# A change to a kernel

A Trainium2 kernel in raw Bass. Each change is traced through the code before it is run; then its result is given, and at the end why.

## The inputs

From the reference program:

~~~python
D_MODEL = 1024
BATCH = 1
SEQ = 2048
DEPTH = 1
DEC_BATCH = 8
DEC_SEQ = 1
PAST_LEN = 16384
PAGE_SIZE = 128
MIX_DIM = D_MODEL
CONV_DIM = MIX_DIM // 2
CONV_W = 3
MLSTM_DIM = MIX_DIM - CONV_DIM
MLSTM_HEADS = 4
MLSTM_DQK = MLSTM_DIM // MLSTM_HEADS
MLSTM_DV = MLSTM_DIM // MLSTM_HEADS
MLSTM_CHUNK = 64
N_MEM = 256
X_HEADS = 4
X_HEAD_DIM = D_MODEL // X_HEADS
D_FF = -(-8 * D_MODEL // (3 * 256)) * 256
IN_DIM = 3 * CONV_DIM + 4 * MLSTM_DIM + 2 * MLSTM_HEADS
EPS = 1e-6
kernel_name = 'hymba_conv_mlstm_memxattn_step'
_drawn_inputs = setup_inputs
def setup_inputs(seed: int = 0) -> dict:
    key = jax.random.key(seed)
    ks = jax.random.split(key, 32)
    nrm = jax.random.normal
    f = jnp.float32
    b_in = 0.02 * nrm(ks[10], (DEPTH, IN_DIM), f)
    b_in = b_in.at[:, -MLSTM_HEADS:].add(jnp.linspace(3.0, 6.0, MLSTM_HEADS, dtype=f))
    return {
        'x_prompt': nrm(ks[0], (BATCH, SEQ, D_MODEL), f),
        'x_sample': nrm(ks[1], (DEC_BATCH, DEC_SEQ, D_MODEL), f),
        'mem_prompt': nrm(ks[2], (BATCH, N_MEM, D_MODEL), f),
        'state_conv': nrm(ks[3], (DEPTH, DEC_BATCH, CONV_W - 1, CONV_DIM), f),
        'state_mlstm_C': 0.3 * nrm(ks[4], (DEPTH, DEC_BATCH, MLSTM_HEADS, MLSTM_DV, MLSTM_DQK), f),
        'state_mlstm_n': 0.3 * nrm(ks[5], (DEPTH, DEC_BATCH, MLSTM_HEADS, MLSTM_DQK), f),
        'state_mlstm_m': nrm(ks[6], (DEPTH, DEC_BATCH, MLSTM_HEADS), f),
        'cache_mem_k': nrm(ks[7], (DEPTH, DEC_BATCH, N_MEM, X_HEADS, X_HEAD_DIM), f),
        'cache_mem_v': nrm(ks[8], (DEPTH, DEC_BATCH, N_MEM, X_HEADS, X_HEAD_DIM), f),
        'g_mix': 1.0 + 0.02 * nrm(ks[9], (DEPTH, D_MODEL), f),
        'w_in': nrm(ks[11], (DEPTH, D_MODEL, IN_DIM), f) * D_MODEL ** -0.5,
        'b_in': b_in,
        'conv_w': nrm(ks[12], (DEPTH, CONV_W, CONV_DIM), f) * CONV_W ** -0.5,
        'g_mh': 1.0 + 0.02 * nrm(ks[13], (DEPTH, MLSTM_DIM), f),
        'w_out': nrm(ks[14], (DEPTH, MIX_DIM, D_MODEL), f) * MIX_DIM ** -0.5,
        'g_cross': 1.0 + 0.02 * nrm(ks[15], (DEPTH, D_MODEL), f),
        'g_mem': 1.0 + 0.02 * nrm(ks[16], (DEPTH, D_MODEL), f),
        'w_xq': nrm(ks[17], (DEPTH, D_MODEL, X_HEADS * X_HEAD_DIM), f) * D_MODEL ** -0.5,
        'w_xkv': nrm(ks[18], (DEPTH, D_MODEL, 2 * X_HEADS * X_HEAD_DIM), f) * D_MODEL ** -0.5,
        'w_xo': nrm(ks[19], (DEPTH, X_HEADS * X_HEAD_DIM, D_MODEL), f) * (X_HEADS * X_HEAD_DIM) ** -0.5,
        'g_ffn': 1.0 + 0.02 * nrm(ks[20], (DEPTH, D_MODEL), f),
        'w_gu': nrm(ks[21], (DEPTH, D_MODEL, 2 * D_FF), f) * D_MODEL ** -0.5,
        'w_down': nrm(ks[22], (DEPTH, D_FF, D_MODEL), f) * D_FF ** -0.5,
        'g_final': 1.0 + 0.02 * nrm(ks[23], (D_MODEL,), f),
    }
def setup_inputs(seed=0):
    import zlib
    import numpy as np
    out = dict(_drawn_inputs(seed))
    spreads = {}
    factors = {'g_mh': 8.0, 'g_cross': 8.0, 'g_mem': 2.854, 'g_ffn': 4.813, 'g_final': 2.893}
    for name, (base, spread) in spreads.items():
        noise = np.random.default_rng([zlib.crc32(name.encode()), seed]).standard_normal(out[name].shape)
        drawn = base * np.exp(spread * noise) if base else spread * noise
        out[name] = __import__('jax').numpy.asarray(drawn.astype(out[name].dtype))
    for name, factor in factors.items():
        out[name] = (out[name] * factor).astype(out[name].dtype)
    return out
~~~

## The kernel

This version passes the check below. Parts that the changes do not touch are left out, as marked.

~~~python
from contextlib import ExitStack
import numpy as np
import concourse.bass as bass
from concourse import mybir
F32 = mybir.dt.float32
F32R = mybir.dt.float32r
ALU = mybir.AluOpType
ACT = mybir.ActivationFunctionType
AX = mybir.AxisListType
P = 128
D = 1024
KT = D // P
SEQ = 2048
NDEC = 8
BLOCKS = 4
TOK = SEQ // BLOCKS
DEC = NDEC // BLOCKS
W = TOK + DEC
GROUPS = [(0, 258), (258, W - 258)]
HEADS = 4
NMEM = 256
MT = NMEM // P
CHUNK = 128
CH = TOK // CHUNK
FF = 2816
FFG = [8, 7, 7]
EPS = 1e-6
KSCALE = P ** -0.5
XSCALE = 256 ** -0.5
MASKED = -1e30
G_KV = 16
O_GATE = 0
O_HEAD = 2
PER_HEAD = 7
O_OUT = O_HEAD + HEADS * PER_HEAD
O_XQ = O_OUT + KT
O_XO = O_XQ + KT
O_FF = []
_o = O_XO + KT
for _n in FFG:
    O_FF.append(_o)
    _o += 2 * _n + KT
G_BLK = _o
G_ALL = G_KV + BLOCKS * G_BLK
C_BIN = 0
C_NBO = 28
C_BK = 32
C_GI, C_GF = 36, 37
C_CW = 38
C_GMH = 50
C_GMIX, C_GCROSS, C_GMEM, C_GFFN, C_GFIN = 54, 62, 70, 78, 86
C_EPS = 94
NCST = 96
STEPS = {"v_gate": 14, "v_head": 28, "v_att": 12}
class Steps:
    def __init__(self, eng, sem, base, name, per):
        self.eng, self.sem, self.base, self.n, self.name, self.per = eng, sem, base, 0, name, per
    def __call__(self, ins):
        ins.then_inc(self.sem, 1)
        self.n += 1
    def settle(self):
        self.eng.wait_ge(self.sem, self.base + self.n)
    def end(self):
        if self.per != self.n:
            raise ValueError(f"{self.name}: {self.n} steps, declared {self.per}")
class Gemm:
    def __init__(self, half, k=0):
        self.half, self.k = half + k // 2, k % 2
    def at(self, k):
        return Gemm(self.half, self.k + k)
    @property
    def slot(self):
        return self.k
    @property
    def twice(self):
        return self.half * 4 + 2 * self.k
def trunk(nc, x_blk, mem_x, w_kv, w_st, cst_d, mats_d, st_conv, st_c, st_n, st_m, kc_d, vc_d,
          y, o_pconv, o_pc, o_pm, o_mk, o_mv, o_sconv, o_sc, o_sn, o_sm, rows_d):
    with ExitStack() as ctx:
        def sb(name, shape, dt=F32):
            return ctx.enter_context(nc.sbuf_tensor(name, shape, dt))
        def sem(name):
            return ctx.enter_context(nc.semaphore(name))
        def one(ap):
            return ap.rearrange("o p c -> (o p) c")
# ... lines 86 to 118 left out
        def cut(which, n, reset_to=None):
            if reset_to is not None:
                cursor[which] = reset_to
            a = cursor[which]
            cursor[which] = a + n
            t = big if which == "big" else work
            return t[:, a:a + n]
        qf, kf, vf, of = (cut("big", W) for _ in range(4))
# ... lines 127 to 144 left out
        hraw = cut("work", W)
        hsq = cut("work", W)
# ... lines 147 to 167 left out
        gb = ctx.enter_context(nc.psum_tensor("gb", [P, 4, 512], F32))
        ta = ctx.enter_context(nc.psum_tensor("ta", [P, 2, 512], F32))
        tb = ctx.enter_context(nc.psum_tensor("tb", [P, 512], F32))
        td = ctx.enter_context(nc.psum_tensor("td", [P, 512], F32))
        def sems(names):
            return [sem(n) for n in names.split()]
        cst_loaded, memx_loaded, xnext_loaded, x_loaded, set_up = sems(
# ... lines 175 to 179 left out
        ssq_done, ln_done, r_done = sems("ssq_done ln_done r_done")
        v_gate, v_head, v_att, v_dec, v_ffn = sems("v_gate v_head v_att v_dec v_ffn")
        a_gate, a_head = sems("a_gate a_head")
        gate_i, ls_done, rows_pre, rows_exp, rows_stored = sems("gate_i ls_done rows_pre rows_exp rows_stored")
        bc_loaded, bc_used, c_loaded, n_loaded, st_stored = sems("bc_loaded bc_used c_loaded n_loaded st_stored")
        bias_done, acol_t, acol_done, e_pre, e_done = sems("bias_done acol_t acol_done e_pre e_done")
        t_done, ktv_done, w_done, vs_done, qg_done = sems("t_done ktv_done w_done vs_done qg_done")
        n_done, nd_evac, state_done = sems("n_done nd_evac state_done")
        td_done, dk_done, dvs_done, dupd_done, dstate_done, dn_done, dnd_evac = sems(
            "td_done dk_done dvs_done dupd_done dstate_done dn_done dnd_evac")
        h_done, hsq_done, hn_done, hr_done, sig_pre = sems("h_done hsq_done hn_done hr_done sig_pre")
        conv_bias, yc_done, yh_done, y_hi, y_lo = sems("conv_bias yc_done yh_done y_hi y_lo")
        cache_loaded, kvh_done, s_done, mx_done, exp_done, p_done, pt_done, pt_evac = sems(
            "cache_loaded kvh_done s_done mx_done exp_done p_done pt_done pt_evac")
        pv_done, o_hi, o_lo, qd_done, do_hi, do_lo = sems("pv_done o_hi o_lo qd_done do_hi do_lo")
        ds_done, ds_evac, dst_done, dmx_done, dexp_done, dp_done, dpt_done, dpt_evac, dpv_done = sems(
            "ds_done ds_evac dst_done dmx_done dexp_done dp_done dpt_done dpt_evac dpv_done")
        dp_seen = sem("dp_seen")
        e_ffn, h_ffn, hid_hi, hid_lo = sems("e_ffn h_ffn hid_hi hid_lo")
        y_ready, y_stored, out_stored, vt_done, vt_evac, kv_stored = sems(
            "y_ready y_stored out_stored vt_done vt_evac kv_stored")
        m_stored, mdec_loaded, cvin_loaded, cv_stored = sems("m_stored mdec_loaded cvin_loaded cv_stored")
        def g_head(b, j, u):
            return Gemm(b * (G_BLK // 2) + j * PER_HEAD + (G_KV + O_HEAD) // 2, u * PER_HEAD)
        def g_blk(b, off, j=0):
            return Gemm(b * (G_BLK // 2) + j + (G_KV + off) // 2)
        def read_out(eng, g):
            eng.wait_ge(evacuated, g.twice + 6)
        def tile(t, e, n=1):
            return t[:, bass.ds(e, 1), :].rearrange("p o c -> p (o c)")
# ... lines 210 to 230 left out
        def _(pool):
            with pool.Fori(0, G_ALL // 2 + 1, 1) as j:
                for i in range(2):
                    pool.wait_ge(w_hi_done, j * 2 + i + 1)
                    pool.tensor_tensor(w_lo[:, i, :], w_raw[:, i, :], w_hi[:, i, :].bitcast(F32),
                                       ALU.subtract).then_inc(w_lo_done, 1)
        @block.tensor
        def _(pe):
# ... lines 239 to 249 left out
            def gemm(g, hi, lo, kts=KT, kwait=None, after=(None, None)):
                pe.wait_ge(w_lo_done, g.half * 2 + g.k + 1)
                for n, (col, wd) in enumerate(GROUPS):
                    group(g, n, col, wd, hi, lo, kts, kwait)
                    if after[n]:
                        after[n]()
            def sumsq(acc, banks, width=W):
                parts = GROUPS if width == W else [(0, width)]
                for bank, (col, wd) in zip(banks, parts):
                    mm = pe.matmul(bank[:, 0:wd], ones, acc[:, col:col + wd], start=True, stop=True)
                mm.then_inc(ssq_done, 1)
# ... lines 261 to 280 left out
            with pe.Fori(0, BLOCKS, 1) as b:
# ... lines 282 to 286 left out
                with pe.Fori(0, 2, 1) as j:
                    for u in range(2):
                        hd = b * 4 + j * 2 + u
                        def acols():
                            pe.wait_ge(rows_pre, b + 1)
                            pe.wait_ge(hr_done, hd + 1)
                            for c in range(CH):
                                t = pe.transpose(td[:, c * P:(c + 1) * P], a_row[:, c * P:(c + 1) * P], ident)
                            t.then_inc(acol_t, 1)
                        def t_part(c):
                            bank = ta[:, c % 2, :]
                            if c == 0:
                                pe.wait_ge(bias_done, hd * 3 + 3)
                            if c >= 2:
                                pe.wait_ge(ktv_done, hd * CH + (c - 1))
# ... lines 302 to 324 left out
                        def tdec():
                            pe.wait_ge(ktv_done, hd * CH + 3)
                            pe.wait_ge(w_done, hd * CH + 3)
                            for i in range(DEC):
                                pe.transpose(ta[0:1, 0, i * 256:i * 256 + P], kf[:, TOK + i:TOK + i + 1], ident)
                                t = pe.transpose(ta[0:1, 0, i * 256 + P:i * 256 + 2 * P],
                                                 vf[:, TOK + i:TOK + i + 1], ident)
                            t.then_inc(td_done, 1)
                        def dupd():
                            pe.wait_ge(dvs_done, hd + 1)
                            pe.wait_ge(acol_done, hd + 1)
                            for i in range(DEC):
                                mm = pe.matmul(td[:, i * 256:(i + 1) * 256], dk[0:1, i, 0:P], dvs[0:1, i, :],
                                               start=True, stop=True)
                            mm.then_inc(dupd_done, 1)
                        def dnum():
                            pe.wait_ge(dstate_done, hd + 1)
                            pe.wait_ge(state_done, hd * 5 + 5)
                            for i in range(DEC):
                                q1 = qf[:, TOK + i:TOK + i + 1]
                                pe.matmul(tb[:, i:i + 1], ds_dec[:, i, 0:P], q1, start=True, stop=True)
                                mm = pe.matmul(tb[:, DEC + i:DEC + i + 1], ds_dec[:, i, P:2 * P], q1,
                                               start=True, stop=True)
                            mm.then_inc(dn_done, 1)
                        def hnorm():
                            pe.wait_ge(hsq_done, hd * 2 + 2)
                            pe.wait_ge(dnd_evac, hd + 1)
                            pe.matmul(td[:, 0:GROUPS[0][1]], ones, hsq[:, 0:GROUPS[0][1]], start=True, stop=True)
                            pe.matmul(tb[:, 0:GROUPS[1][1]], ones, hsq[:, GROUPS[1][0]:W],
                                      start=True, stop=True).then_inc(hn_done, 1)
                        g = g_head(b, j, u)
                        for i in range(3):
# ... lines 357 to 383 left out
                    def ptrans(hd, ts):
                        for t in ts:
                            pe.wait_ge(p_done, hd * 4 + (t + 1))
                            if t >= 2:
                                pe.wait_ge(pt_evac, hd * 4 + (t - 1))
                            for mt in range(MT):
                                m = pe.transpose((tb, td)[t % 2][:, mt * P:(mt + 1) * P],
                                                 prob[:, t, mt * P:(mt + 1) * P], ident)
                            m.then_inc(pt_done, 1)
                    def pv(hd):
                        pe.wait_ge(pt_evac, hd * 4 + 4)
                        for dt, bank in enumerate((td[:, :], ta[:, 0, :])):
                            for mt in range(MT):
                                mm = pe.matmul(bank, vh[:, mt, dt * P:(dt + 1) * P], prob_t[:, mt, :],
                                               start=(mt == 0), stop=(mt == MT - 1))
                            mm.then_inc(pv_done, 1)
# ... lines 400 to 463 left out
        def _(act):
            act.preload_act_table_set("natural_log_exp_and_others")
            def w_high(g):
                s = g.slot
                act.wait_ge(w_loaded[s], g.half * 16 + 32)
                act.wait_ge(group_done, g.twice + 2)
                act.activation(w_hi[:, s, :], w_raw[:, s, :], ACT.Copy).then_inc(w_hi_done, 1)
            def col(c):
                return cst[:, c:c + 1]
            def dyn(c, e):
                return cst[:, bass.ds(e + c, 1)]
            def rnorm(r, banks, index, width=W):
                act.wait_ge(ssq_done, index + 1)
                parts = GROUPS if width == W else [(0, width)]
                for bank, (c, wd) in zip(banks, parts):
                    a = act.activation(lnt[:, c:c + wd], bank[:, 0:wd], ACT.Ln, scale=1.0 / D, bias=col(C_EPS))
                a.then_inc(ln_done, 1)
                act.wait_ge(ln_done, index + 1)
                act.activation(r[:, 0:width], lnt[:, 0:width], ACT.Exp, scale=-0.5).then_inc(r_done, 1)
            act.wait_ge(cst_loaded, 32)
            act.wait_ge(memx_loaded, 16)
            for k in range(KT):
                act.activation(xn_hi[:, k, 0:NMEM], memx[:, k, :], ACT.Copy, scale=col(C_GMEM + k)).then_inc(mix_hi, 1)
                act.wait_ge(mix_acc, k + 1)
                act.activation(sq_mix[:, 0:NMEM], memx[:, k, :], ACT.Square).then_inc(mix_sq, 1)
            for i in range(2):
                act.wait_ge(w_loaded[i], 16)
# ... lines 491 to 507 left out
            for k in range(KT):
                act.activation(xn_hi[:, k, :], x_next[:, k, :], ACT.Copy, scale=col(C_GMIX + k)).then_inc(mix_hi, 1)
                act.wait_ge(mix_acc, 9 + k + 1)
                act.activation(sq_mix[:], x_next[:, k, :], ACT.Square).then_inc(mix_sq, 1)
            act.wait_ge(kv_stored, 32)
            with act.Fori(0, BLOCKS, 1) as b:
# ... lines 514 to 519 left out
                read_out(act, g)
                act.activation(gi, gi, ACT.Identity, bias=col(C_GI)).then_inc(gate_i, 1)
                w_high(g.at(1))
                read_out(act, g.at(1))
# ... lines 524 to 529 left out
                st.settle()
                act.activation(gt1, gt1, ACT.Ln, bias=1.0).then_inc(ls_done, 1)
                st.end()
                act.wait_ge(rows_pre, b + 1)
                act.activation(rows[:, W:2 * W + DEC], rows[:, W:2 * W + DEC], ACT.Exp)
                act.activation(rows[:, 2 * W + DEC:], rows[:, 2 * W + DEC:], ACT.Exp, scale=-1.0).then_inc(rows_exp, 1)
                act.wait_ge(rows_exp, b + 1)
                act.dma_start(rows_d, rows[0:P:32, :]).then_inc(rows_stored, 16)
                act.dma_start(one(o_sm[bass.ds(b, 1)]), m_deco[:]).then_inc(m_stored, 16)
                act.wait_ge(y_stored, b * 16 + 16)
                act.dma_start(x[:], one(x_blk[bass.ds(b, 1)]).rearrange("p (k c) -> p k c", k=KT)).then_inc(x_loaded, 16)
                act.wait_ge(rows_stored, b * 16 + 16)
                with act.Fori(0, 2, 1) as j:
                    for u in range(2):
                        h = j * 2 + u
                        hd = b * 4 + j * 2 + u
                        g = g_head(b, j, u)
                        act.wait_ge(bc_used, hd + 1)
                        act.dma_start(bc, rows_d[bass.ds(h, 1), :].to_broadcast([P, 3 * W + DEC])).then_inc(bc_loaded, 16)
                        act.wait_ge(st_stored, hd * 32 + 32)
                        act.dma_start(ds_dec[:, :, 0:P], one(st_c[bass.ds(hd, 1)]).rearrange("p (s c) -> p s c", s=DEC)).then_inc(c_loaded, 16)
                        act.dma_start(n_dec, one(st_n[bass.ds(hd, 1)])).then_inc(n_loaded, 16)
                        w_high(g.at(0))
                        read_out(act, g.at(0))
                        act.activation(qf, qf, ACT.Identity, bias=dyn(C_BIN + u * 7, j * 14)).then_inc(bias_done, 1)
                        w_high(g.at(1))
                        read_out(act, g.at(1))
                        act.activation(kf, kf, ACT.Identity, scale=KSCALE, bias=dyn(C_BK + u, j * 2)).then_inc(bias_done, 1)
                        w_high(g.at(2))
                        read_out(act, g.at(2))
                        act.activation(vf, vf, ACT.Identity, bias=dyn(C_BIN + u * 7 + 2, j * 14)).then_inc(bias_done, 1)
                        act.wait_ge(acol_t, hd + 1)
                        act.activation(a_col.rearrange("p c h -> p (c h)"),
                                       td[:, :].rearrange("p (i r) -> p i r", r=32)[:, :, 0], ACT.Copy).then_inc(acol_done, 1)
                        act.wait_ge(acol_done, hd + 1)
                        act.wait_ge(e_pre, hd + 1)
                        for c in range(CH):
                            act.activation(emat[:, c * P:(c + 1) * P], emat[:, c * P:(c + 1) * P], ACT.Exp,
                                           bias=a_col[:, c, bass.ds(h, 1)]).then_inc(e_done, 1)
                        w_high(g.at(3))
                        def ktv_evac(c):
                            act.wait_ge(t_done, hd * CH + (c + 1))
                            if c >= 2:
                                act.wait_ge(n_done, hd * CH + (c - 1))
                            act.activation(ktv[:, c % 2, 0:2 * P], ta[:, c % 2, 0:2 * P], ACT.Copy).then_inc(ktv_done, 1)
                        def nd(c):
                            act.wait_ge(n_done, hd * CH + (c + 1))
                            act.activation(numden[:, :, c * P:(c + 1) * P],
                                           tb[:, 0:2 * P].rearrange("p (a c) -> p a c", a=2), ACT.Copy).then_inc(nd_evac, 1)
                        ktv_evac(0)
                        ktv_evac(1)
                        read_out(act, g.at(3))
                        act.activation(of, of, ACT.Exp, scale=-1.0, bias=dyn(C_NBO + u, j * 2)).then_inc(sig_pre, 1)
                        nd(0)
                        ktv_evac(2)
                        w_high(g.at(4))
                        read_out(act, g.at(4))
                        act.activation(cgb, cgb, ACT.Identity, bias=dyn(C_BIN + u * 7 + 4, j * 14)).then_inc(conv_bias, 1)
                        nd(1)
                        ktv_evac(3)
                        nd(2)
                        act.wait_ge(td_done, hd + 1)
                        act.activation(dk[0:1, :, 0:2 * P], ta[0:1, 0, :].rearrange("p (s c) -> p s c", s=DEC),
                                       ACT.Copy).then_inc(dk_done, 1)
                        w_high(g.at(5))
                        read_out(act, g.at(5))
                        act.activation(cgc, cgc, ACT.Identity, bias=dyn(C_BIN + u * 7 + 5, j * 14)).then_inc(conv_bias, 1)
                        nd(3)
                        act.wait_ge(h_done, hd * 3 + 1)
                        act.activation(hsq[:, 0:3 * P], hraw[:, 0:3 * P], ACT.Square).then_inc(hsq_done, 1)
                        act.wait_ge(dn_done, hd + 1)
                        act.activation(numden[:, :, TOK:W], tb[:, 0:2 * DEC].rearrange("p (a c) -> p a c", a=2),
                                       ACT.Copy).then_inc(dnd_evac, 1)
                        act.wait_ge(h_done, hd * 3 + 3)
                        act.activation(hsq[:, 3 * P:W], hraw[:, 3 * P:W], ACT.Square).then_inc(hsq_done, 1)
                        w_high(g.at(6))
                        read_out(act, g.at(6))
                        act.activation(chc, chc, ACT.Identity, bias=dyn(C_BIN + u * 7 + 6, j * 14)).then_inc(conv_bias, 1)
                        act.wait_ge(hn_done, hd + 1)
                        for bank, (c, wd) in zip((td, tb), GROUPS):
                            a = act.activation(hr[:, c:c + wd], bank[:, 0:wd], ACT.Ln, scale=1.0 / P, bias=col(C_EPS))
                        a.then_inc(a_head, 1)
                        act.wait_ge(a_head, hd + 1)
                        act.activation(hr, hr, ACT.Exp, scale=-0.5).then_inc(hr_done, 1)
                        act.wait_ge(yc_done, hd + 1)
                        act.activation(tile(act_hi, h), yc, ACT.Copy).then_inc(y_hi, 1)
                        act.wait_ge(yh_done, hd + 1)
                        act.activation(tile(act_hi, h + 4), hraw, ACT.Copy).then_inc(y_hi, 1)
                        act.dma_start(one(o_sc[bass.ds(hd, 1)]).rearrange("p (s c) -> p s c", s=DEC), ds_dec[:, :, 0:P]).then_inc(st_stored, 16)
                        act.dma_start(one(o_sn[bass.ds(hd, 1)]), n_dec).then_inc(st_stored, 16)
                act.wait_ge(y_lo, b * 8 + 8)
                act.dma_start(one(o_sconv[bass.ds(b, 1)]), cv_out[:].rearrange("p a b c -> p (a b c)")).then_inc(cv_stored, 16)
                act.dma_start(kc, one(kc_d[bass.ds(b, 1)]).rearrange("p (i m) -> p i m", m=NMEM)).then_inc(cache_loaded, 16)
                act.dma_start(vc, one(vc_d[bass.ds(b, 1)]).rearrange("p (i d) -> p i d", d=D)).then_inc(cache_loaded, 16)
                def res_tile(g, e, use, gain):
                    act.wait_ge(res_acc, b * 27 + e + (use * 9 + 1))
                    read_out(act, g)
                    if gain is not None:
                        act.activation(tile(xn_hi, e), tile(x, e), ACT.Copy, scale=dyn(gain, e)).then_inc(res_hi, 1)
                    act.activation(sq_res[:], tile(x, e), ACT.Square).then_inc(res_sq, 1)
                with act.Fori(0, KT // 2, 1) as j:
                    for i in range(2):
                        g = g_blk(b, O_OUT, j).at(i)
                        w_high(g)
                        res_tile(g, j * 2 + i, 0, C_GCROSS)
                rnorm(r_res, (ta[:, 0, :], ta[:, 1, :]), b * 4 + 2)
                act.wait_ge(st_stored, b * (32 * HEADS) + 32 * (HEADS + 1))
                with act.Fori(0, 2, 1) as j:
                    def kv_head(hd, h):
                        act.wait_ge(o_lo, hd * 2 + 1)
                        act.activation(kh, mem_kt[:, bass.ds(h * 2, 2), :], ACT.Copy)
                        act.activation(vh, mem_v[:, :, bass.ds(h * 256, 256)], ACT.Copy).then_inc(kvh_done, 1)
                    def soft(hd):
                        for t in range(4):
                            act.wait_ge(mx_done, hd * 2 + (t // 2 + 1))
                            act.activation(prob[:, t, :], ta[:, t // 2, (t % 2) * 256:(t % 2) * 256 + 256], ACT.Exp,
                                           scale=XSCALE, bias=mx[:, t, 1:2], accum_out=mx[:, t, 2:3]).then_inc(exp_done, 1)
                    def pt(hd):
                        for t in range(4):
                            act.wait_ge(pt_done, hd * 4 + (t + 1))
                            act.activation(prob_t[:, :, t * P:(t + 1) * P],
                                           (tb, td)[t % 2][:, 0:256].rearrange("p (m c) -> p m c", m=MT),
                                           ACT.Copy).then_inc(pt_evac, 1)
                    def out_high(hd, h):
                        for dt, bank in enumerate((td[:, :], ta[:, 0, :])):
                            act.wait_ge(pv_done, hd * 2 + (dt + 1))
                            act.activation(act_hi[:, bass.ds(h * 2 + dt, 1), 0:TOK].rearrange("p o c -> p (o c)"), bank,
                                           ACT.Copy).then_inc(o_hi, 1)
                    h0 = j * 2
                    hd0 = b * 4 + j * 2
                    g = g_blk(b, O_XQ, j * 2)
                    w_high(g.at(0))
                    w_high(g.at(1))
                    kv_head(hd0, h0)
                    soft(hd0)
                    w_high(g.at(2))
                    pt(hd0)
                    w_high(g.at(3))
                    out_high(hd0, h0)
                    kv_head(hd0 + 1, h0 + 1)
# ... lines 670 to 689 left out
                for gr, size in enumerate(FFG):
                    with act.Fori(0, size, 1) as f:
                        g = g_blk(b, O_FF[gr], f)
                        w_high(g)
                        read_out(act, g)
                        act.activation(et, gt, ACT.Exp, scale=-1.0).then_inc(e_ffn, 1)
                        w_high(g.at(1))
                        act.wait_ge(h_ffn, b * 22 + f + (fo + 1))
# ... lines 698 to 701 left out
                    with act.Fori(0, KT // 2, 1) as j:
                        for i in range(2):
                            g = g_blk(b, O_FF[gr] + 2 * size, j).at(i)
                            w_high(g)
                            if gr == len(FFG) - 1:
                                e = j * 2 + i
                                res_tile(g, e, 2, None)
                                act.wait_ge(mix_acc, b * 9 + e + 19)
                                act.activation(tile(xn_hi, e), tile(x_next, e), ACT.Copy, scale=dyn(C_GMIX, e)).then_inc(mix_hi, 1)
                                act.activation(sq_mix[:], tile(x_next, e), ACT.Square).then_inc(mix_sq, 1)
                rnorm(r_res, (ta[:, 0, :], ta[:, 1, :]), b * 4 + 4)
                act.wait_ge(y_ready, b * 8 + 8)
# ... lines 714 to 725 left out
        def _(v):
            def col(c):
                return cst[:, c:c + 1]
            def dyn(c, e):
                return cst[:, bass.ds(e + c, 1)]
            v.sem_inc(evacuated, 4)
            for s, n in ((hr_done, 1), (o_lo, 1), (bc_used, 1), (y_stored, 16), (m_stored, 16), (cv_stored, 16),
                         (st_stored, 32)):
                v.sem_inc(s, n)
            v.memset(acc_mix[:], 0.0).then_inc(mix_acc, 1)
            for t, val in ((d0[:], 0.0), (state[:], 0.0), (carry[:], 0.0), (m_st[:], 0.0)):
                v.memset(t, val).then_inc(set_up, 1)
            v.wait_ge(cst_loaded, 32)
            nbias = [(C_NBO + h, C_BIN + 7 * h + 3, -1.0) for h in range(HEADS)]
            nbias += [(C_BK + h, C_BIN + 7 * h + 1, KSCALE) for h in range(HEADS)]
            for dst, src, f in nbias:
                v.tensor_scalar(col(dst), col(src), f, None, ALU.mult).then_inc(set_up, 1)
            v.wait_ge(set_up, 4 + len(nbias))
            def prep(src, k, gain, hi, lo, hi_sem, hi_count, lo_sem):
                v.wait_ge(hi_sem, hi_count)
                v.scalar_tensor_tensor(out=lo, in0=src, scalar=gain, in1=hi, op0=ALU.mult,
                                       op1=ALU.subtract).then_inc(lo_sem, 1)
            def add_sq(acc, sq, sq_sem, count, acc_sem, acc_count, width=W):
                v.wait_ge(sq_sem, count)
                v.wait_ge(acc_sem, acc_count)
                v.tensor_tensor(acc[:, 0:width], acc[:, 0:width], sq[:, 0:width], ALU.add).then_inc(acc_sem, 1)
            v.wait_ge(memx_loaded, 16)
            for k in range(KT):
# ... lines 754 to 770 left out
            def evac_one(g, n, f):
                v.wait_ge(group_done, g.twice + (n + 1))
                c, wd = GROUPS[n]
                f(slice(c, c + wd), gb[:, 2 * g.slot + n, 0:wd]).then_inc(evacuated, 1)
            def evac(g, f):
                for n in range(2):
                    evac_one(g, n, f)
            def scaled(dst, r):
                return lambda c, ps: v.tensor_tensor(dst[:, c], ps, r[:, c], ALU.mult)
            with v.Fori(0, BLOCKS, 1) as b:
                st = Steps(v, v_gate, b * STEPS["v_gate"], "v_gate", STEPS["v_gate"])
# ... lines 782 to 809 left out
                v.tensor_tensor(rows[:, W:W + TOK].rearrange("p (c l) -> p c l", c=CH),
                                m_st[:, 0:CH].rearrange("p (c o) -> p c o", o=1).to_broadcast([P, CH, P]),
                                rows[:, 0:TOK].rearrange("p (c l) -> p c l", c=CH), ALU.subtract).then_inc(rows_pre, 1)
                v.wait_ge(rows_pre, b + 1)
                st(v.tensor_copy(m_st[:, 0:1], m_st[:, CH:CH + 1]))
                st.end()
                with v.Fori(0, 2, 1) as j:
                    for u in range(2):
# ... lines 818 to 821 left out
                        st = Steps(v, v_head, hd * per, "v_head", per)
# ... lines 823 to 826 left out
                        v.tensor_tensor(emat.rearrange("p (c l) -> p c l", c=CH),
                                        maskneg.rearrange("p (o l) -> p o l", o=1).to_broadcast([P, CH, P]),
                                        bc[:, 0:TOK].rearrange("p (c l) -> p c l", c=CH), ALU.subtract).then_inc(e_pre, 1)
                        evac(g.at(2), scaled(vf, r_mix))
                        v.wait_ge(bias_done, hd * 3 + 1)
                        v.tensor_tensor(qg[:, 0:TOK], qf[:, 0:TOK], bc[:, W:W + TOK], ALU.mult).then_inc(qg_done, 1)
                        evac(g.at(3), scaled(of, r_mix))
                        def wv(c):
                            s = c % 2
                            last = emat[:, c * P + P - 1:c * P + P]
                            v.wait_ge(ktv_done, hd * CH + (c + 1))
                            v.wait_ge(e_done, hd * CH + (c + 1))
                            v.tensor_tensor(w_sb[:, s, :], ta[:, s, 2 * P:3 * P], emat[:, c * P:(c + 1) * P],
                                            ALU.mult).then_inc(w_done, 1)
                            v.tensor_scalar(vs_sb[:, s, :], ktv[:, s, P:3 * P], last, None, ALU.mult).then_inc(vs_done, 1)
                        def update(c):
                            decay = bc[:, W + c * P + P - 1:W + c * P + P]
                            v.wait_ge(nd_evac, hd * CH + (c + 1))
                            v.wait_ge(state_done, hd * 5 + (c + 1))
                            v.scalar_tensor_tensor(out=ws, in0=ws, scalar=decay, in1=tb[:, 2 * P:4 * P],
                                                   op0=ALU.mult, op1=ALU.add).then_inc(state_done, 1)
                        def h_cols(c0, c1):
                            num, den = numden[:, 0, c0:c1], numden[:, 1, c0:c1]
                            st(v.scalar_tensor_tensor(out=den, in0=den, scalar=-1.0, in1=den, op0=ALU.mult, op1=ALU.max))
                            st.settle()
                            st(v.tensor_tensor(den, den, bc[:, 2 * W + DEC + c0:2 * W + DEC + c1], ALU.max))
                            st.settle()
                            st(v.reciprocal(den, den))
                            st.settle()
                            v.tensor_tensor(hraw[:, c0:c1], num, den, ALU.mult).then_inc(h_done, 1)
                        def sigmoid(c0, c1):
                            st(v.reciprocal(of[:, c0:c1], of[:, c0:c1]))
                        wv(0)
                        wv(1)
                        evac_one(g.at(4), 0, scaled(cgb, r_mix))
                        update(0)
                        v.wait_ge(sig_pre, hd + 1)
                        st(v.tensor_scalar(of, of, 1.0, None, ALU.add))
                        wv(2)
                        st.settle()
                        sigmoid(0, 2 * P)
                        evac_one(g.at(4), 1, scaled(cgb, r_mix))
                        update(1)
                        wv(3)
                        sigmoid(2 * P, W)
                        evac_one(g.at(5), 0, scaled(cgc, r_mix))
                        update(2)
                        v.wait_ge(dk_done, hd + 1)
                        for i in range(DEC):
                            a = v.tensor_scalar(dvs[0:1, i, :], dk[0:1, i, P:3 * P], bc[0:1, 2 * W + i:2 * W + i + 1],
                                                None, ALU.mult)
                        a.then_inc(dvs_done, 1)
                        h_cols(0, 3 * P)
                        evac_one(g.at(5), 1, scaled(cgc, r_mix))
                        update(3)
                        v.wait_ge(c_loaded, hd * 16 + 16)
                        v.wait_ge(n_loaded, hd * 16 + 16)
                        v.wait_ge(state_done, hd * 5 + 5)
                        for i in range(DEC):
# ... lines 886 to 889 left out
                        for i in range(DEC):
                            st(v.scalar_tensor_tensor(out=ds_dec[:, i, :], in0=ds_dec[:, i, :],
                                                      scalar=bc[:, W + TOK + i:W + TOK + i + 1],
                                                      in1=td[:, i * 256:(i + 1) * 256], op0=ALU.mult, op1=ALU.add))
                        st.settle()
                        v.tensor_copy(n_dec, ds_dec[:, :, P]).then_inc(dstate_done, 1)
                        v.wait_ge(nd_evac, hd * CH + 4)
                        h_cols(3 * P, TOK)
                        evac_one(g.at(6), 0, scaled(chc, r_mix))
                        v.wait_ge(dnd_evac, hd + 1)
                        h_cols(TOK, W)
                        v.wait_ge(h_done, hd * 3 + 3)
                        v.sem_inc(bc_used, 1)
                        evac_one(g.at(6), 1, scaled(chc, r_mix))
# ... lines 904 to 919 left out
                        st(v.scalar_tensor_tensor(out=yc[:, TOK:W], in0=cin[:, 1, :], scalar=tap[1],
                                                  in1=yc[:, TOK:W], op0=ALU.mult, op1=ALU.add))
                        st.settle()
                        st(v.scalar_tensor_tensor(out=yc, in0=ub[:, 2:W + 2], scalar=tap[2], in1=yc,
                                                  op0=ALU.mult, op1=ALU.add))
                        st.settle()
                        v.tensor_tensor(yc, yc, cgb, ALU.mult).then_inc(yc_done, 1)
                        v.wait_ge(y_hi, hd * 2 + 1)
                        v.tensor_tensor(tile(act_lo, h), yc, tile(act_hi, h).bitcast(F32), ALU.subtract).then_inc(y_lo, 1)
                        v.wait_ge(hr_done, hd + 2)
                        st(v.tensor_tensor(hraw, hraw, hr, ALU.mult))
                        st.settle()
                        v.scalar_tensor_tensor(out=hraw, in0=hraw, scalar=dyn(C_GMH + u, j * 2), in1=of,
                                               op0=ALU.mult, op1=ALU.mult).then_inc(yh_done, 1)
                        v.wait_ge(y_hi, hd * 2 + 2)
                        v.tensor_tensor(tile(act_lo, h + 4), hraw, tile(act_hi, h + 4).bitcast(F32),
                                        ALU.subtract).then_inc(y_lo, 1)
                        st.end()
                def add_x(e):
                    xt = tile(x, e)
                    return lambda c, ps: v.tensor_tensor(x_cols(e, c), x_cols(e, c), ps, ALU.add)
                def x_cols(e, c):
                    return x[:, bass.ds(e, 1), c].rearrange("p o c -> p (o c)")
                def res_tile(g, e, use, gain):
                    read_out(v, g)
                    if gain is not None:
                        prep(tile(x, e), None, dyn(gain, e), tile(xn_hi, e).bitcast(F32), tile(xn_lo, e),
                             res_hi, b * 16 + e + (use * 8 + 1), res_lo)
                    add_sq(acc_res, sq_res, res_sq, b * 24 + e + (use * 8 + 1), res_acc, b * 27 + e + (use * 9 + 1))
# ... lines 949 to 957 left out
                with v.Fori(0, 2, 1) as j:
                    per = STEPS["v_att"]
                    st = Steps(v, v_att, (b * 2 + j) * per, "v_att", per)
                    def soft(hd):
                        for i in range(2):
                            v.wait_ge(s_done, hd * 2 + (i + 1))
                            st(v.tensor_reduce(mx[:, 2 * i:2 * i + 2, 0], ta[:, i, :].rearrange("p (t m) -> p t m", t=2),
                                               AX.X, ALU.max))
                            st.settle()
                            v.tensor_scalar(mx[:, 2 * i:2 * i + 2, 1], mx[:, 2 * i:2 * i + 2, 0], -XSCALE, None,
                                            ALU.mult).then_inc(mx_done, 1)
                        for t in range(4):
                            v.wait_ge(exp_done, hd * 4 + (t + 1))
                            st(v.reciprocal(mx[:, t, 3:4], mx[:, t, 2:3]))
                            st.settle()
                            v.tensor_scalar(prob[:, t, :], prob[:, t, :], mx[:, t, 3:4], None, ALU.mult).then_inc(p_done, 1)
                    def out_low(hd, h):
                        for dt, bank in enumerate((td[:, :], ta[:, 0, :])):
                            v.wait_ge(o_hi, hd * 2 + (dt + 1))
                            o = [t[:, bass.ds(h * 2 + dt, 1), 0:TOK].rearrange("p o c -> p (o c)") for t in (act_lo, act_hi)]
                            v.tensor_tensor(o[0], bank, o[1].bitcast(F32), ALU.subtract).then_inc(o_lo, 1)
                    def q_dec(u, g, h):
                        read_out(v, g)
                        v.tensor_copy(qd[:, bass.ds(h * 2, 2), :], q_att[:, u, :, TOK:W]).then_inc(qd_done, 1)
# ... lines 982 to 1006 left out
                v.tensor_tensor(act_lo[:, :, TOK:W], td[:, 0:16].rearrange("p (k i) -> p k i", i=DEC),
                                act_hi[:, :, TOK:W].bitcast(F32), ALU.subtract).then_inc(do_lo, 1)
                with v.Fori(0, KT // 2, 1) as j:
                    for i in range(2):
# ... lines 1011 to 1016 left out
                for gr, size in enumerate(FFG):
                    with v.Fori(0, size, 1) as f:
# ... lines 1019 to 1033 left out
                        v.wait_ge(hid_hi, fi + 1)
                        v.tensor_tensor(tile(act_lo, f), ht, tile(act_hi, f).bitcast(F32), ALU.subtract).then_inc(hid_lo, 1)
                        st.end()
                    fo += size
# ... lines 1038 to 1051 left out
def kernel(x_prompt, x_sample, mem_prompt, state_conv, state_mlstm_C, state_mlstm_n, state_mlstm_m,
# ... lines 1053 to 1057 left out
    A = np.ascontiguousarray
    def feat(a):
        return A(np.asarray(a).T.reshape(KT, P, -1).transpose(1, 0, 2))
    def chunk(w, c0, n=P):
        k = w.shape[0] // P
        out = np.zeros((P, KT, P), f)
        out[:, :k, :n] = w[:, c0:c0 + n].reshape(k, P, n).transpose(1, 0, 2)
        return out.reshape(P, KT * P)
# ... lines 1066 to 1073 left out
    GO = 7 * C2
# ... lines 1075 to 1083 left out
    st = list(gate_w)
# ... lines 1085 to 1135 left out
    aps = {n: nc.dram_tensor(n, a.shape, F32, kind="ExternalInput").ap() for n, a in ins.items()}
    aps.update({n: nc.dram_tensor(n, s, F32, kind="ExternalOutput").ap() for n, s in outs.items()})
    aps["rows_d"] = nc.dram_tensor("rows_d", (HEADS, 3 * W + DEC), F32, kind="Internal").ap()
    trunk(nc, **aps)
    res = run_bass_kernel_spmd(nc, [ins], core_ids=[0]).results[0]
    def tokens(a, n):
        return a.transpose(2, 1, 0).reshape(n, D)
# ... lines 1143 to 1157 left out
~~~

## The check

Each version is built for the chip and then run in the instruction-level simulator with its race detector on. The run must end, and the outputs must be finite and agree with the reference within bounds. A version can fail by a data race, a semaphore race, a deadlock, NaN or inf, wrong values, a read of memory that it has not written, or a refusal by the build. The simulator fills memory that was never written with NaN and refuses most reads of bytes that still belong to an earlier tile.

## Change 1, to the kernel above

~~~diff
--- before.py
+++ after.py
@@ -43,7 +43,6 @@
 G_BLK = _o
 G_ALL = G_KV + BLOCKS * G_BLK
 C_BIN = 0
-C_NBO = 28
 C_BK = 32
 C_GI, C_GF = 36, 37
 C_CW = 38
@@ -51,7 +50,7 @@
 C_GMIX, C_GCROSS, C_GMEM, C_GFFN, C_GFIN = 54, 62, 70, 78, 86
 C_EPS = 94
 NCST = 96
-STEPS = {"v_gate": 14, "v_head": 28, "v_att": 12}
+STEPS = {"v_gate": 14, "v_head": 26, "v_att": 12}
 class Steps:
     def __init__(self, eng, sem, base, name, per):
         self.eng, self.sem, self.base, self.n, self.name, self.per = eng, sem, base, 0, name, per
@@ -187,7 +186,7 @@
         n_done, nd_evac, state_done = sems("n_done nd_evac state_done")
         td_done, dk_done, dvs_done, dupd_done, dstate_done, dn_done, dnd_evac = sems(
             "td_done dk_done dvs_done dupd_done dstate_done dn_done dnd_evac")
-        h_done, hsq_done, hn_done, hr_done, sig_pre = sems("h_done hsq_done hn_done hr_done sig_pre")
+        h_done, hsq_done, hn_done, hr_done, a_sig, sig_pre, sig_done = sems("h_done hsq_done hn_done hr_done a_sig sig_pre sig_done")
         conv_bias, yc_done, yh_done, y_hi, y_lo = sems("conv_bias yc_done yh_done y_hi y_lo")
         cache_loaded, kvh_done, s_done, mx_done, exp_done, p_done, pt_done, pt_evac = sems(
             "cache_loaded kvh_done s_done mx_done exp_done p_done pt_done pt_evac")
@@ -538,6 +537,7 @@
                 act.dma_start(one(o_sm[bass.ds(b, 1)]), m_deco[:]).then_inc(m_stored, 16)
                 act.wait_ge(y_stored, b * 16 + 16)
                 act.dma_start(x[:], one(x_blk[bass.ds(b, 1)]).rearrange("p (k c) -> p k c", k=KT)).then_inc(x_loaded, 16)
+                w_high(g_blk(b, O_HEAD))
                 act.wait_ge(rows_stored, b * 16 + 16)
                 with act.Fori(0, 2, 1) as j:
                     for u in range(2):
@@ -546,13 +546,12 @@
                         g = g_head(b, j, u)
                         act.wait_ge(bc_used, hd + 1)
                         act.dma_start(bc, rows_d[bass.ds(h, 1), :].to_broadcast([P, 3 * W + DEC])).then_inc(bc_loaded, 16)
+                        w_high(g.at(1))
+                        read_out(act, g.at(0))
+                        act.activation(qf, qf, ACT.Identity, bias=dyn(C_BIN + u * 7, j * 14)).then_inc(bias_done, 1)
                         act.wait_ge(st_stored, hd * 32 + 32)
                         act.dma_start(ds_dec[:, :, 0:P], one(st_c[bass.ds(hd, 1)]).rearrange("p (s c) -> p s c", s=DEC)).then_inc(c_loaded, 16)
                         act.dma_start(n_dec, one(st_n[bass.ds(hd, 1)])).then_inc(n_loaded, 16)
-                        w_high(g.at(0))
-                        read_out(act, g.at(0))
-                        act.activation(qf, qf, ACT.Identity, bias=dyn(C_BIN + u * 7, j * 14)).then_inc(bias_done, 1)
-                        w_high(g.at(1))
                         read_out(act, g.at(1))
                         act.activation(kf, kf, ACT.Identity, scale=KSCALE, bias=dyn(C_BK + u, j * 2)).then_inc(bias_done, 1)
                         w_high(g.at(2))
@@ -566,7 +565,6 @@
                         for c in range(CH):
                             act.activation(emat[:, c * P:(c + 1) * P], emat[:, c * P:(c + 1) * P], ACT.Exp,
                                            bias=a_col[:, c, bass.ds(h, 1)]).then_inc(e_done, 1)
-                        w_high(g.at(3))
                         def ktv_evac(c):
                             act.wait_ge(t_done, hd * CH + (c + 1))
                             if c >= 2:
@@ -576,32 +574,41 @@
                             act.wait_ge(n_done, hd * CH + (c + 1))
                             act.activation(numden[:, :, c * P:(c + 1) * P],
                                            tb[:, 0:2 * P].rearrange("p (a c) -> p a c", a=2), ACT.Copy).then_inc(nd_evac, 1)
+                        def lsg(i, *args, **kw):
+                            if i:
+                                act.wait_ge(a_sig, hd * 3 + i)
+                            act.activation(hsq, *args, **kw).then_inc(a_sig, 1)
                         ktv_evac(0)
+                        w_high(g.at(3))
                         ktv_evac(1)
                         read_out(act, g.at(3))
-                        act.activation(of, of, ACT.Exp, scale=-1.0, bias=dyn(C_NBO + u, j * 2)).then_inc(sig_pre, 1)
+                        lsg(0, of, ACT.Abs, bias=dyn(C_BIN + u * 7 + 3, j * 14))
                         nd(0)
+                        lsg(1, hsq, ACT.Exp, scale=-1.0)
                         ktv_evac(2)
                         w_high(g.at(4))
+                        nd(1)
+                        ktv_evac(3)
+                        lsg(2, hsq, ACT.Ln, bias=1.0)
                         read_out(act, g.at(4))
                         act.activation(cgb, cgb, ACT.Identity, bias=dyn(C_BIN + u * 7 + 4, j * 14)).then_inc(conv_bias, 1)
-                        nd(1)
-                        ktv_evac(3)
                         nd(2)
                         act.wait_ge(td_done, hd + 1)
                         act.activation(dk[0:1, :, 0:2 * P], ta[0:1, 0, :].rearrange("p (s c) -> p s c", s=DEC),
                                        ACT.Copy).then_inc(dk_done, 1)
+                        act.wait_ge(sig_pre, hd + 1)
+                        act.activation(of, of, ACT.Exp).then_inc(sig_done, 1)
                         w_high(g.at(5))
+                        nd(3)
+                        act.wait_ge(h_done, hd * 3 + 1)
+                        act.activation(hsq[:, 0:2 * P], hraw[:, 0:2 * P], ACT.Square).then_inc(hsq_done, 1)
                         read_out(act, g.at(5))
                         act.activation(cgc, cgc, ACT.Identity, bias=dyn(C_BIN + u * 7 + 5, j * 14)).then_inc(conv_bias, 1)
-                        nd(3)
-                        act.wait_ge(h_done, hd * 3 + 1)
-                        act.activation(hsq[:, 0:3 * P], hraw[:, 0:3 * P], ACT.Square).then_inc(hsq_done, 1)
                         act.wait_ge(dn_done, hd + 1)
                         act.activation(numden[:, :, TOK:W], tb[:, 0:2 * DEC].rearrange("p (a c) -> p a c", a=2),
                                        ACT.Copy).then_inc(dnd_evac, 1)
                         act.wait_ge(h_done, hd * 3 + 3)
-                        act.activation(hsq[:, 3 * P:W], hraw[:, 3 * P:W], ACT.Square).then_inc(hsq_done, 1)
+                        act.activation(hsq[:, 2 * P:W], hraw[:, 2 * P:W], ACT.Square).then_inc(hsq_done, 1)
                         w_high(g.at(6))
                         read_out(act, g.at(6))
                         act.activation(chc, chc, ACT.Identity, bias=dyn(C_BIN + u * 7 + 6, j * 14)).then_inc(conv_bias, 1)
@@ -615,6 +622,7 @@
                         act.activation(tile(act_hi, h), yc, ACT.Copy).then_inc(y_hi, 1)
                         act.wait_ge(yh_done, hd + 1)
                         act.activation(tile(act_hi, h + 4), hraw, ACT.Copy).then_inc(y_hi, 1)
+                        w_high(g.at(7))
                         act.dma_start(one(o_sc[bass.ds(hd, 1)]).rearrange("p (s c) -> p s c", s=DEC), ds_dec[:, :, 0:P]).then_inc(st_stored, 16)
                         act.dma_start(one(o_sn[bass.ds(hd, 1)]), n_dec).then_inc(st_stored, 16)
                 act.wait_ge(y_lo, b * 8 + 8)
@@ -627,11 +635,15 @@
                     if gain is not None:
                         act.activation(tile(xn_hi, e), tile(x, e), ACT.Copy, scale=dyn(gain, e)).then_inc(res_hi, 1)
                     act.activation(sq_res[:], tile(x, e), ACT.Square).then_inc(res_sq, 1)
-                with act.Fori(0, KT // 2, 1) as j:
+                with act.Fori(0, KT // 2 - 1, 1) as j:
                     for i in range(2):
                         g = g_blk(b, O_OUT, j).at(i)
-                        w_high(g)
                         res_tile(g, j * 2 + i, 0, C_GCROSS)
+                        w_high(g.at(1))
+                g = g_blk(b, O_OUT, KT // 2 - 1)
+                res_tile(g, KT - 2, 0, C_GCROSS)
+                w_high(g.at(1))
+                res_tile(g.at(1), KT - 1, 0, C_GCROSS)
                 rnorm(r_res, (ta[:, 0, :], ta[:, 1, :]), b * 4 + 2)
                 act.wait_ge(st_stored, b * (32 * HEADS) + 32 * (HEADS + 1))
                 with act.Fori(0, 2, 1) as j:
@@ -736,8 +748,7 @@
             for t, val in ((d0[:], 0.0), (state[:], 0.0), (carry[:], 0.0), (m_st[:], 0.0)):
                 v.memset(t, val).then_inc(set_up, 1)
             v.wait_ge(cst_loaded, 32)
-            nbias = [(C_NBO + h, C_BIN + 7 * h + 3, -1.0) for h in range(HEADS)]
-            nbias += [(C_BK + h, C_BIN + 7 * h + 1, KSCALE) for h in range(HEADS)]
+            nbias = [(C_BK + h, C_BIN + 7 * h + 1, KSCALE) for h in range(HEADS)]
             for dst, src, f in nbias:
                 v.tensor_scalar(col(dst), col(src), f, None, ALU.mult).then_inc(set_up, 1)
             v.wait_ge(set_up, 4 + len(nbias))
@@ -854,21 +865,17 @@
                             st(v.reciprocal(den, den))
                             st.settle()
                             v.tensor_tensor(hraw[:, c0:c1], num, den, ALU.mult).then_inc(h_done, 1)
-                        def sigmoid(c0, c1):
-                            st(v.reciprocal(of[:, c0:c1], of[:, c0:c1]))
                         wv(0)
                         wv(1)
                         evac_one(g.at(4), 0, scaled(cgb, r_mix))
                         update(0)
-                        v.wait_ge(sig_pre, hd + 1)
-                        st(v.tensor_scalar(of, of, 1.0, None, ALU.add))
                         wv(2)
-                        st.settle()
-                        sigmoid(0, 2 * P)
                         evac_one(g.at(4), 1, scaled(cgb, r_mix))
                         update(1)
                         wv(3)
-                        sigmoid(2 * P, W)
+                        h_cols(0, 2 * P)
+                        v.wait_ge(a_sig, hd * 3 + 1)
+                        st(v.tensor_scalar(of, of, dyn(C_BIN + u * 7 + 3, j * 14), 0.0, ALU.add, ALU.min))
                         evac_one(g.at(5), 0, scaled(cgc, r_mix))
                         update(2)
                         v.wait_ge(dk_done, hd + 1)
@@ -876,7 +883,9 @@
                             a = v.tensor_scalar(dvs[0:1, i, :], dk[0:1, i, P:3 * P], bc[0:1, 2 * W + i:2 * W + i + 1],
                                                 None, ALU.mult)
                         a.then_inc(dvs_done, 1)
-                        h_cols(0, 3 * P)
+                        v.wait_ge(a_sig, hd * 3 + 3)
+                        st.settle()
+                        v.tensor_tensor(of, of, hsq, ALU.subtract).then_inc(sig_pre, 1)
                         evac_one(g.at(5), 1, scaled(cgc, r_mix))
                         update(3)
                         v.wait_ge(c_loaded, hd * 16 + 16)
@@ -894,7 +903,7 @@
                         st.settle()
                         v.tensor_copy(n_dec, ds_dec[:, :, P]).then_inc(dstate_done, 1)
                         v.wait_ge(nd_evac, hd * CH + 4)
-                        h_cols(3 * P, TOK)
+                        h_cols(2 * P, TOK)
                         evac_one(g.at(6), 0, scaled(chc, r_mix))
                         v.wait_ge(dnd_evac, hd + 1)
                         h_cols(TOK, W)
@@ -926,6 +935,7 @@
                         v.tensor_tensor(yc, yc, cgb, ALU.mult).then_inc(yc_done, 1)
                         v.wait_ge(y_hi, hd * 2 + 1)
                         v.tensor_tensor(tile(act_lo, h), yc, tile(act_hi, h).bitcast(F32), ALU.subtract).then_inc(y_lo, 1)
+                        v.wait_ge(sig_done, hd + 1)
                         v.wait_ge(hr_done, hd + 2)
                         st(v.tensor_tensor(hraw, hraw, hr, ALU.mult))
                         st.settle()
~~~

### Trace

1. The diff in order.
 - `C_NBO` goes; `STEPS["v_head"]` changes from 28 to 26.
 - Semaphores `a_sig` and `sig_done` are added.
 - ACT: `w_high` of head gemm 0 moves ahead of `rows_stored`. In the head, `w_high(g.at(1))` and the q bias precede the `ds_dec`/`n_dec` loads.
 - `w_high(g.at(3))` moves behind `ktv_evac(0)`. `lsg` writes `hsq` three times. `nd(1)`, `ktv_evac(3)` and `nd(3)` move ahead of `read_out`. An Exp on `of` is added, and the Square split moves from 3P to 2P.
 - `w_high(g.at(7))` ends each head, and the O_OUT loop is rotated.
 - VectorE: `nbias` loses four entries, the reciprocals of `of` go, an add/min and a subtract arrive, the `h_cols` cuts become 0, 2P, TOK, W, and a `sig_done` wait is added.

2. What does `w_high(g)` convert? It waits `group_done >= g.twice + 2`, which is the completion of gemm g, and `w_loaded[s] >= half*16 + 32`, the slot's next load. Gemm g itself waits `w_lo_done >= index + 1`, and the pool loop makes G_ALL + 2 conversions. So `w_high(g)` feeds gemm g+2. Each call must therefore come in index order, exactly once.

3. The indices, relative to H = half of `g_head(b,0,0)` = 27b-style base + 9. `g_blk(b, O_HEAD)` has (16+2)//2 = 9, slot 0, the same gemm. For u=0, `at(7)` is Gemm(H,7) = half H+3, k=1, which equals `g_head(b,0,1)`. For u=1, `at(7)` is Gemm(H+3,8) = half H+7, k=0, which equals `g_head(b,1,0)`. After the last head it is H+14 = 23, and O_OUT = 30 gives (16+30)//2 = 23. Within a head the calls are 1 to 7, so nothing repeats.

4. The O_OUT rotation: j=0, i=0 gives tile 0, then w_high 1; j=0, i=1 gives tile 1, w_high 2; j=2, i=1 gives tile 5, w_high 6. The tail does tile 6, w_high 7, tile 7. `KT - 2` = 6 and `KT - 1` = 7 match the `res_acc` indices. The order r0, w1, r1, ... is the old one; only w0 moved. This closes.

5. Can the early `w_high` calls block? The one before `rows_stored` needs head gemm 0. That needs weights from the gate-phase calls and the slot-0 bank emptied by VectorE, neither of which needs `rows_stored` or `bc`. `acols`, if placed nearby, waits `rows_pre >= b+1` (already waited by ACT) and `hr_done >= hd+1` (seeded with 1). `w_high(g.at(7))` needs the next head's gemm 0, or O_OUT gemm 0. The latter needs the eight y tiles; both `y_hi` increments of the head are issued just before, and VectorE's `y_lo` follows them without the state stores. No cycle.

6. `w_high(g.at(3))` behind `ktv_evac(0)`: gemm 5 needs this conversion, so `t_done >= hd*4+1` must not lie behind gemm 5 on PE. The PE interleave is left out (`t_part` and the lines after it). The printed part shows only that t_part(0) waits `bias_done hd*3+3`, which ACT gives earlier, and gemms 3 and 4 have their weights from w_high 1 and 2. The question remains partly open on unseen lines; no printed line makes a cycle.

7. `nd(1)` and `ktv_evac(3)` ahead of `read_out(g.at(4))`: nd(1) needs chunk 1, whose VectorE inputs `wv(1)` and `update(0)` precede. VectorE's `update(1)` waits `nd_evac hd*4+2`, now given earlier. Gemm 6 already has its weights from w_high 4. `nd(3)` ahead of `read_out(g.at(5))` needs `wv(3)` and `update(2)`, both ahead of `evac_one(g.at(5), 1)` on VectorE. Neither stalls.

8. New wait `sig_pre >= hd+1` on ACT, before w_high 5. VectorE must first do `evac_one(g.at(5),0)`, `update(2)` (nd_evac 3, given by `nd(2)`), `dk_done` (given just above) and `a_sig >= hd*3+3` (lsg 2 issued). Formerly ACT's w_high 5 waited on complete gemm 5 at the same place, so gemm 5 needs nothing from ACT beyond `dk_done`. The wait is met.

9. Races on `hsq`. Was the earlier head's `hsq` still being read by PE when `lsg(0)` writes? ACT waited `hn_done >= hd+1` in that head, on the last matmul; the Trainium skill's TensorE page has matmuls complete in program order. The three lsg steps are spaced by `a_sig` hd*3+1 and +2. VectorE's subtract reads after +3. The Square overwrites `hsq[:, 0:2P]` after `h_done hd*3+1`, which precedes the subtract, so that wait alone would be too weak; however `act.wait_ge(sig_pre, hd + 1)` stands earlier on ACT and covers the read.

10. Races on `of`. Abs reads it after `read_out(act, g.at(3))`. VectorE's in-place add/min waits `a_sig hd*3+1`, after that read. The subtract has `st.settle()` between. Exp waits `sig_pre`; the final multiply by `of` waits `sig_done`. The next head's evac writes `of` only after the `y_hi hd*2+2` wait, which follows `yh_done` of that multiply. Clean.

11. Is `hsq` free as early as after `ktv_evac(1)`? It is cut straight after `hraw`, with no reset on either. Overlays in lines 127 to 167 are left out, so no alias can be shown. All its new users name the same bytes, and Abs writes the full W before Exp reads.

12. `h_cols(0, 2P)` after `update(1)`: chunks 0 and 1 of `numden` are covered by `nd_evac hd*4+2`. ACT's `nd(2)` writes columns 2P to 3P, disjoint. `h_cols(2P, TOK)` follows `nd_evac hd*4+4`. Squares [0:2P] and [2P:W] use h_done 1 and 3; `hsq_done` still rises by 2. `bc_used` still follows `h_done` 3.

13. Step count: minus one add and two reciprocals, plus one add/min, `h_cols` still three calls: 28 − 3 + 1 = 26. The declared number holds.

14. Values: x = of + bias. min(x,0) − ln(1+exp(−|x|)) is ln sigmoid(x), and Exp gives the sigmoid. Bias column `C_BIN + u*7 + 3` with j*14 is 7h+3, the source of the removed negated column. The exponent never exceeds 0, so nothing overflows. The Trainium skill's ScalarE page puts abs as filler in every table set, and the preloaded set holds exp and ln.

15. `set_up` now ends at 4 + 4 = 8 rather than 12; the printed waiter uses `4 + len(nbias)`. Another waiter with a fixed 12 would hang, but none is printed. No printed line reads `C_NBO` after the change.

16. `ds_dec` loads still follow `st_stored hd*32+32`, and stores still follow `dn_done`. The later load is awaited by `c_loaded` and `n_loaded` on VectorE only at the decode update, with ACT free to issue it after the q bias.

17. Weighing: every printed hazard has a closing line. The riskiest new access is the Square over `hsq` while VectorE may read it, closed by `act.wait_ge(sig_pre, hd + 1)`. The residual risk is a hang from the unseen PE order around `ktv_evac(0)` or an unseen alias of `hsq`. The forecast is a pass.

Verdict before the run: it passes the check (chance of passing: 83 in 100).

### Result

The version passed the check.

## Why change 1 passed

A near version deadlocked:

~~~text
DeadlockException: Deadlock detected!
simulate(): machine quiescent with 13 timeline(s) still parked — deadlock:
  Core 0: ACT waits for PE, PE waits for DVE, DVE waits for ACT.
  The program has branches, so an instruction said to be still to come may never run.
  Core 0: ACT is stuck at I-3973 (Activation, kernel.py:469): group_done (Sem109) is 92 and must be >= 94. PE I-419 (Matmult, kernel.py:245) adds 1 on each pass of its loop, and PE is stuck in that loop at I-1665; 71 more instructions would add to it.
[cut]
~~~

From that version to this one:

~~~diff
--- before.py
+++ after.py
@@ -621,7 +621,7 @@
                         act.wait_ge(yc_done, hd + 1)
                         act.activation(tile(act_hi, h), yc, ACT.Copy).then_inc(y_hi, 1)
-                        w_high(g.at(7))
                         act.wait_ge(yh_done, hd + 1)
                         act.activation(tile(act_hi, h + 4), hraw, ACT.Copy).then_inc(y_hi, 1)
+                        w_high(g.at(7))
                         act.dma_start(one(o_sc[bass.ds(hd, 1)]).rearrange("p (s c) -> p s c", s=DEC), ds_dec[:, :, 0:P]).then_inc(st_stored, 16)
                         act.dma_start(one(o_sn[bass.ds(hd, 1)]), n_dec).then_inc(st_stored, 16)
@@ -636,9 +636,13 @@
                         act.activation(tile(xn_hi, e), tile(x, e), ACT.Copy, scale=dyn(gain, e)).then_inc(res_hi, 1)
                     act.activation(sq_res[:], tile(x, e), ACT.Square).then_inc(res_sq, 1)
-                with act.Fori(0, KT // 2, 1) as j:
+                with act.Fori(0, KT // 2 - 1, 1) as j:
                     for i in range(2):
                         g = g_blk(b, O_OUT, j).at(i)
                         res_tile(g, j * 2 + i, 0, C_GCROSS)
                         w_high(g.at(1))
+                g = g_blk(b, O_OUT, KT // 2 - 1)
+                res_tile(g, KT - 2, 0, C_GCROSS)
+                w_high(g.at(1))
+                res_tile(g.at(1), KT - 1, 0, C_GCROSS)
                 rnorm(r_res, (ta[:, 0, :], ta[:, 1, :]), b * 4 + 2)
                 act.wait_ge(st_stored, b * (32 * HEADS) + 32 * (HEADS + 1))
@@ -667,4 +671,5 @@
                     hd0 = b * 4 + j * 2
                     g = g_blk(b, O_XQ, j * 2)
+                    w_high(g.at(0))
                     w_high(g.at(1))
                     kv_head(hd0, h0)
~~~

The easiest place to break was the last head's `w_high(g.at(7))`. For block 0, `g_head(0, 1, 1)` is built as `Gemm(16, 7)`, which is stored as half 19, k 1. Its `at(7)` is half 23, k 0, the first O_OUT gemm. `w_high` waits `group_done >= g.twice + 2`, which is 92 + 2 = 94.

The near run stops there: `group_done (Sem109) is 92 and must be >= 94`. Since 92 is 46 gemms at 2 each (16 + 2 + 28), every gate and head gemm is done and gemm 46 is not.

In the near version that call stood before `act.wait_ge(yh_done, hd + 1)` and the second `y_hi`. The O_OUT gemm needs the y tiles' low parts (PE's own wait is in left-out lines). VectorE forms the last one only after `v.wait_ge(y_hi, hd * 2 + 2)`, which is 8 for hd = 3. ACT would give that increment behind the stuck call. This is the message's cycle: ACT waits for PE, PE for DVE, DVE for ACT. The exact PE and DVE waits are likely, since the message does not name them.

In the passing version `act.activation(tile(act_hi, h + 4), hraw, ACT.Copy).then_inc(y_hi, 1)` stands before `w_high(g.at(7))`, so the cycle is open. The deciding rule comes from code and message: an in-order queue must issue what a gemm needs before it waits on that gemm.

On a chip. No chip run of this version is shown, and a pass in the simulator leaves that open.

The trace in hindsight. Step 5 decided it: it saw that `w_high(g.at(7))` reaches O_OUT gemm 0 and that both `y_hi` increments come first. Step 17 ranked the `hsq` Square as the riskiest access, while the near run shows this order was the tighter spot.

Step 3 has one false value, "27b-style base + 9". `G_BLK` is 54 + 24 + 22 + 22 = 122, so the base is 61b + 9. Its block 0 result, 23, still holds.

Steps 6, 11 and 15 left doubts on unprinted lines: PE's order around `ktv_evac(0)`, an alias of `hsq`, and a fixed `set_up` waiter. The pass settles them for the simulator only. Step 8's account of what gemm 5 needs was an inference from the older order, and it held.

To carry over. When a weight conversion that waits on a gemm's completion is moved earlier on ACT, work out which gemm it means on the last loop trip, and check that every ACT increment that gemm depends on, through VectorE too, is issued before the call.
